# A change to a kernel

A Trainium2 kernel in raw Bass. Each change is traced through the code before it is run; then its result is given, and at the end why.

## The inputs

From the reference program:

~~~python
D_MODEL = 1024
BATCH = 1
SEQ = 128
DEPTH = 2
DEC_BATCH = 1
DEC_SEQ = 512
PAST_LEN = 256
GRID_W = 64
N_EVEN = (DEPTH + 1) // 2
N_ODD = DEPTH // 2
N_MOD = 9
D_FF = 2816
EPS = 1e-6
ROPE_BASE = 10000.0
NEG = -1e30
MLA_HEADS = 8
MLA_NOPE = 64
MLA_ROPE = 32
MLA_QK = MLA_NOPE + MLA_ROPE
MLA_V = 64
MLA_Q_LORA = 256
MLA_KV_LORA = 128
M_HEADS = 4
M_DK = 64
M_DV = 128
M_CHUNK = 128
S_HEADS = 16
S_KV_HEADS = 4
S_GROUP = S_HEADS // S_KV_HEADS
S_HEAD_DIM = 64
S_WINDOW = 128
S_BLOCK = 128
DENSE_Q_BLOCK = 128
DENSE_SWEEP_KEYS = 2048
EVEN_SPLITS = (MLA_Q_LORA, MLA_KV_LORA, MLA_ROPE, M_HEADS * M_DK, M_HEADS * M_DK, M_HEADS * M_DV, M_HEADS * M_DV, 4 * M_HEADS)
EVEN_SPLIT_IDX = tuple(int(v) for v in np.cumsum(EVEN_SPLITS)[:-1])
EVEN_IN = sum(EVEN_SPLITS)
EVEN_MIX = MLA_HEADS * MLA_V + M_HEADS * M_DV
ODD_IN = (S_HEADS + 2 * S_KV_HEADS) * S_HEAD_DIM
ODD_MIX = S_HEADS * S_HEAD_DIM
kernel_name = 'hybrid_mla_mlstm_swa_flow_step'
~~~

The reference program's inputs, by name, type and shape:

~~~text
x_prompt: float32 [1, 128, 1024]
x_sample: float32 [1, 512, 1024]
cache_mla_ckv: float32 [1, 1, 256, 128]
cache_mla_krope: float32 [1, 1, 256, 32]
state_mlstm_C: float32 [1, 1, 2, 4, 64, 128]
state_mlstm_n: float32 [1, 1, 2, 4, 64]
state_mlstm_m: float32 [1, 1, 2, 4]
cache_swa_k: float32 [1, 1, 4, 256, 64]
cache_swa_v: float32 [1, 1, 4, 256, 64]
c: float32 [1, 1024]
c_ctx: float32 [1024]
ada_w: float32 [2, 1024, 9216]
ada_b: float32 [2, 9216]
norm_g: float32 [2, 6, 1024]
ffn_w_gate: float32 [2, 2, 1024, 2816]
ffn_w_up: float32 [2, 2, 1024, 2816]
ffn_w_down: float32 [2, 2, 2816, 1024]
even_w_in: float32 [1, 1024, 1968]
mla_g_qa: float32 [1, 256]
mla_g_kva: float32 [1, 128]
mla_w_qb: float32 [1, 256, 768]
mla_w_kvb: float32 [1, 128, 1024]
mlstm_gate_b: float32 [1, 16]
mlstm_g_out: float32 [1, 512]
even_w_out: float32 [1, 1024, 1024]
odd_w_in: float32 [1, 1024, 1536]
swa_sink: float32 [1, 16]
odd_w_out: float32 [1, 1024, 1024]
~~~

## The kernel

This version passes the check below. Parts that the changes do not touch are left out, as marked.

~~~python
from contextlib import ExitStack
import concourse.bass as bass
from concourse import mybir
F32 = mybir.dt.float32
F32R = mybir.dt.float32r
BF16 = mybir.dt.bfloat16
ACT = mybir.ActivationFunctionType
ALU = mybir.AluOpType
AX = mybir.AxisListType
P = 128
D = 1024
KT = D // P
CTX, LAT = 128, 512
T = CTX + LAT
TH = T // 2
PAST = 256
FF = 2816
FT = FF // P
NMOD = 9
# ... lines 20 to 22 left out
MLA_QK = NOPE + ROPE
M_HEADS, M_DK, M_DV = 4, 64, 128
CHUNKS = T // P
S_HEADS, KV_HEADS, HEAD = 16, 4, 64
KEYS = CTX + PAST + LAT
# ... lines 28 to 35 stand in the diff
    for lay in range(2):
        out = []
        for h in range((MLA_HEADS, KV_HEADS)[lay]):
            for ns in (((-1, 0),), ((-1, 0), (1,), (2,), (3,)))[lay]:
                step = []
# ... lines 41 to 52 left out
def build(nc, io, upto=6):
    with ExitStack() as ctx:
        def sb(name, shape, dt=F32):
            return ctx.enter_context(nc.sbuf_tensor(name, shape, dt))
        def sem(name):
            return ctx.enter_context(nc.semaphore(name))
        xT = sb("xT", [P, KT, T])
# ... lines 60 to 62 left out
        ones = sb("ones", [P, P])
        eps_col = sb("eps_col", [P, 1])
        mods = sb("mods", [P, 2 * NMOD * KT, 2])
# ... lines 66 to 68 left out
        neg_sink = sb("neg_sink", [P, 2 * S_HEADS])
        gains = sb("gains", [P, 8])
        row_bias = sb("row_bias", [P, 3])
        m_in = sb("m_in", [P, 8])
        one_col = sb("one_col", [P, 1])
        ident = sb("ident", [P, P])
        causal = sb("causal", [P, 2, P])
        ones_r = sb("ones_r", [P, P], F32R)
        ident_b = sb("ident_b", [P, P], BF16)
        causal_b = sb("causal_b", [P, 2, 4, P], BF16)
        sink_half = sb("sink_half", [P, 3, 64])
# ... lines 80 to 98 stand in the diff
            hx_lo = fsb("hx_lo", [P, KT, T], F32R)
            tmp = fsb("tmp", [P, 2, T])
            silu_g = tmp
# ... lines 102 to 107 stand in the diff
            ssq = scope.enter_context(nc.sbuf_tensor("ssq", [P, T], F32))
        with ExitStack() as scope:
            def esb(name, shape, dt=F32, s=scope):
                return s.enter_context(nc.sbuf_tensor(name, shape, dt))
            for name in ("below_hx_hi", "below_hx_lo"):
# ... lines 113 to 160 left out
        with ExitStack() as scope:
            for name, shape in (("past_y", [P, KT, T]), ("past_sq", [P, 2, T]), ("past_ssq", [P, T])):
                scope.enter_context(nc.sbuf_tensor(name, shape, F32))
# ... lines 164 to 168 left out
        with ExitStack() as scope:
            scope.enter_context(nc.sbuf_tensor("hx_hi_mla", [P, KT // 2, T], F32))
# ... lines 171 to 174 left out
            scope.enter_context(nc.sbuf_tensor("hx_rest", [P, KT, T], F32))
            with ExitStack() as part:
                diag_e = part.enter_context(nc.sbuf_tensor("diag_e", [P, 4, 4, P], F32R))
            with ExitStack() as part:
                g_inter = part.enter_context(nc.sbuf_tensor("g_inter", [P, 2, LAT], F32))
                floor_m = part.enter_context(nc.sbuf_tensor("floor_m", [P, 2, LAT], F32))
        in_loaded, x_loaded, out_stored = sem("in_loaded"), sem("x_loaded"), sem("out_stored")
        mix_loaded, mix_loaded2, mix_loaded3 = sem("mix_loaded"), sem("mix_loaded2"), sem("mix_loaded3")
        const_ready, attn_const = sem("const_ready"), sem("attn_const")
# ... lines 184 to 193 stand in the diff
        xsq_ready, xsq_used, rstd_ready = sem("xsq_ready"), sem("xsq_used"), sem("rstd_ready")
        pre_ready, hxhi_ready, hx_ready = sem("pre_ready"), sem("hxhi_ready"), sem("hx_ready")
        proj_done = sem("proj_done")
        lora_sq, lora_sum, lora_rstd, lora_ready = sem("lora_sq"), sem("lora_sum"), sem("lora_rstd"), sem("lora_ready")
        built, built_act, built_dve = sem("built"), sem("built_act"), sem("built_dve")
        odd_swap, odd_rope = sem("odd_swap"), sem("odd_rope")
        rounded, s_ready, max_done = sem("rounded"), sem("s_ready"), sem("max_done")
        diag_ready, sink_arg, sink_exp, sink_ready = sem("diag_ready"), sem("sink_arg"), sem("sink_exp"), sem("sink_ready")
        st_ready, p_ready, pv_done = sem("st_ready"), sem("p_ready"), sem("pv_done")
        o_ready, o_scaled, ohi_done, o_done = sem("o_ready"), sem("o_scaled"), sem("ohi_done"), sem("o_done")
        gate_rows, gate_act, rows_ready = sem("gate_rows"), sem("gate_act"), sem("rows_ready")
        turn_ready, turn_act, ml_filled = sem("turn_ready"), sem("turn_act"), sem("ml_filled")
        m_ready, kq_ready, decay_arg, decay_ready = sem("m_ready"), sem("kq_ready"), sem("decay_arg"), sem("decay_ready")
        weigh_ready, gain_ready, state_ready = sem("weigh_ready"), sem("gain_ready"), sem("state_ready")
        numden_ready, head_done = sem("numden_ready"), sem("head_done")
# ... lines 209 to 215 stand in the diff
            chained[chain.name] = chained.get(chain.name, 0) + 1
# ... lines 217 to 222 stand in the diff
            return tile.rearrange("p (n t) -> p n t", n=2)
        def split_hi(act, c, slot, tiles, wait_used=True):
            act.wait_ge(raw_ready[slot], (c // 2) * 16 + 16 if isinstance(c, int) else c * 8 + (16 - 8 * slot))
            if wait_used:
                act.wait_ge(w_used, c - 1)
            nc.scalar.copy(w_hi[:, slot, 0:tiles * P], w_raw[:, slot, 0:tiles * P]).then_inc(hi_done, 1)
        def split_lo(dve, c, slot, tiles, wait_used=True):
            dve.wait_ge(hi_done, c + 1)
            if wait_used:
                dve.wait_ge(w_used, c - 1)
            nc.vector.tensor_tensor(w_lo[:, slot, 0:tiles * P], w_raw[:, slot, 0:tiles * P],
                                    w_hi[:, slot, 0:tiles * P], ALU.subtract).then_inc(lo_done, 1)
        def mod_col(layer, idx, k, cond_i):
            j = (layer * NMOD + idx) * KT + k
            return mods[:, j, cond_i:cond_i + 1]
        SUBS = []
        for layer in range(2):
            SUBS += [dict(kind="ffn", f=2 * layer, layer=layer, idx=0), dict(kind="mix", layer=layer, idx=3),
                     dict(kind="ffn", f=2 * layer + 1, layer=layer, idx=6)]
# ... lines 242 to 248 stand in the diff
            gu0 += FT if s["kind"] == "ffn" else 0
        block = ctx.enter_context(nc.Block())
        BUILD = [("kr", 0), ("gi", 0), ("gf", 0)]
        for h in range(MLA_HEADS):
# ... lines 253 to 278 left out
        def pe_attention(pe, layer):
# ... lines 280 to 346 left out
            def block_values(g, j):
# ... lines 348 to 359 left out
                out, last = ps[:, 6 + g["g"] % 2, 0:width], j == g["keys"] - 1
                cols = slice(64 * (h % 2), 64 * (h % 2) + P)
# ... lines 362 to 372 left out
            blocks = []
# ... lines 374 to 394 left out
        def act_attention(act, layer):
# ... lines 396 to 398 left out
            def round_output(g):
                act.wait_ge(o_scaled, g["g"] + 1)
                dst, src = mixed(hx_hi, g, outs)
# ... lines 402 to 443 left out
        def dve_attention(dve, layer):
# ... lines 445 to 447 left out
            def diagonal(out, column, slot, size=4):
                shape = (P, size, P)
# ... lines 450 to 474 left out
            def low_output(g):
                dve.wait_ge(ohi_done, g["g"] + 1)
                dst, src = mixed(hx_lo, g, outs)
                nc.vector.tensor_tensor(dst, src, mixed(hx_hi, g, outs)[0].bitcast(F32),
                                        ALU.subtract).then_inc(o_done, 1)
            def scaled_output(g):
                r, width, par = g["r"], g["size"] * P, g["g"] % 2
# ... lines 482 to 509 left out
        def pe_mixer(pe, s):
            if s["layer"] == 1:
# ... lines 512 to 526 left out
                last = SWA_GROUPS[-1]
# ... lines 528 to 591 left out
            def first(u):
# ... lines 593 to 615 left out
            for u, (head, d) in enumerate(ML_UNITS):
# ... lines 617 to 630 left out
                for b, (h, _, c) in enumerate(ml_blocks(ML_UNITS[u])):
                    cols = slice(b * P, (b + 1) * P)
                    for which in range(2):
                        part = slice(which * P, (which + 1) * P)
# ... lines 635 to 650 left out
        def act_mixer(act, s):
# ... lines 652 to 720 left out
            for h in range(M_HEADS):
                act.wait_ge(hm_f, h + 1)
                nc.scalar.copy(hx_hi[:, 4 + h, :], hm[:, h, :]).then_inc(hm_hi, 1)
        def dve_mixer(dve, s):
            if s["layer"] == 1:
                dve.wait_ge(proj_done, 16 + 12)
                dve.wait_ge(mix_loaded, 16 * (9 + 5))
                for t in range(10):
                    dve.wait_ge(odd_swap, t + 1)
                    nc.vector.tensor_tensor(turned[:, t % 2, :], ps[:, 4 + t % 4, :], rope_o[:, 1, :], ALU.mult)
                    link(dve, dve_chain, nc.vector.tensor_tensor(po[:, t, CTX:T], po[:, t, CTX:T], rope_o[:, 0, :], ALU.mult))
                    nc.vector.tensor_tensor(po[:, t, CTX:T], po[:, t, CTX:T], turned[:, t % 2, :],
                                            ALU.add).then_inc(odd_rope, 1)
                nc.vector.memset(v_new[:, :, :, 1, :], 1.0)
# ... lines 735 to 740 stand in the diff
                nc.vector.scalar_tensor_tensor(out=pa[:, j, :], in0=pa[:, j, :], scalar=gains[:, j:j + 1],
                                               in1=y[:, 3, :], op0=ALU.mult, op1=ALU.mult).then_inc(lora_ready, 1)
            nc.vector.scalar_tensor_tensor(out=ckv_keys[:, 0:CTX], in0=pa[:, 2, 0:CTX], scalar=gains[:, 2:3],
                                           in1=y[:, 4, 0:CTX], op0=ALU.mult, op1=ALU.mult)
            nc.vector.scalar_tensor_tensor(out=ckv_keys[:, CTX + PAST:KEYS], in0=pa[:, 2, CTX:T], scalar=gains[:, 2:3],
                                           in1=y[:, 4, CTX:T], op0=ALU.mult, op1=ALU.mult).then_inc(lora_ready, 1)
# ... lines 747 to 781 left out
            def seen(row, d, c):
                if d == 0:
                    return rows[0:M_HEADS, row, c * P:(c + 1) * P], rows[0:M_HEADS, row, (c + 1) * P - 1:(c + 1) * P]
                part = rows[32:32 + M_HEADS, row, c * P:(c + 1) * P]
# ... lines 786 to 817 left out
            def weights(u):
                (head, d), rs, blocks = ML_UNITS[u], ml_rows(ML_UNITS[u]), ml_blocks(ML_UNITS[u])
                dve.wait_ge(m_ready, u + 1)
                for b, (h, d_b, c) in enumerate(blocks):
                    cols, row = slice(b * P, (b + 1) * P), 32 * d_b + h
# ... lines 823 to 833 left out
                for b, (h, d_b, c) in enumerate(blocks):
                    last = (b + 1) * P - 1 if d_b == 0 else b * P
# ... lines 836 to 838 left out
            def states(u):
# ... lines 840 to 848 left out
                for j in range(3):
                    c, nxt = order[j], order[j + 1]
                    last = c * P - 1 if d == 0 else (c - 1) * P
# ... lines 852 to 894 left out
            for h in range(M_HEADS):
                dve.wait_ge(hm_hi, h + 1)
                nc.vector.tensor_tensor(hx_lo[:, 4 + h, :], hm[:, h, :], hx_hi[:, 4 + h, :].bitcast(F32),
                                        ALU.subtract).then_inc(mix_ready, 1)
        def sp_mixer_loads(sp, s):
            sp.wait_ge(w_used, s["chunk"])
            if s["layer"] == 0:
                sp.dma_start(w_qb[:], io["w_qb"]).then_inc(mix_loaded, 16)
                for h in range(MLA_HEADS):
                    sp.dma_start(kh[NOPE:MLA_QK, h, CTX:CTX + PAST], io["krope_old"]).then_inc(mix_loaded, 16)
            else:
                for e in range(2):
                    sp.dma_start(v_old[:, :, :, 2 * e, :], io["v_old"][:, e]).then_inc(mix_loaded, 16)
                for dst, name in ((k_old, "k_old"), (rope_o, "rope_o"), (swap_o, "swap_o")):
                    sp.dma_start(dst[:], io[name]).then_inc(mix_loaded, 16)
        def sp_mixer_loads2(sp, s):
            sp.wait_ge(w_used, s["chunk"] + 2 * s["tiles_in"])
            if s["layer"] == 0:
                for dst, name in ((rope_e, "rope_e"), (swap_e, "swap_e"), (pick_rows, "pick_rows"), (w_kvb, "w_kvb")):
                    sp.dma_start(dst[:], io[name]).then_inc(mix_loaded2, 16)
                sp.dma_start(ckv_keys[:, CTX:CTX + PAST], io["ckv_old"]).then_inc(mix_loaded2, 16)
                sp.wait_ge(lora_ready, 3)
                sp.dma_start(io["out_ckv"], ckv_keys[:, 0:CTX]).then_inc(out_stored, 16)
                sp.dma_start(io["out_krope"], pm[NOPE:MLA_QK, PM_GATES, 0:CTX]).then_inc(out_stored, 16)
                sp.wait_ge(o_done, len(MLA_GROUPS))
                sp.dma_start(onehot[0:ROWS], io["onehot"]).then_inc(mix_loaded3, 16)
                sp.dma_start(state0[:], io["state0"]).then_inc(mix_loaded3, 16)
                sp.wait_ge(head_done, len(ML_UNITS))
                sp.dma_start(io["out_state"], state_out[:]).then_inc(out_stored, 16)
                sp.dma_start(io["out_m"], m_in[0:ROWS, 6:7]).then_inc(out_stored, 16)
            else:
                sp.wait_ge(proj_done, 16 + 12)
# ... lines 927 to 958 stand in the diff
                            load(2 * b + (chunk + q), q, ffn_dn[f, b, q], 11)
                    chunk += 2 * KT
                else:
                    name = ("even", "odd")[s["layer"]]
                    for q in range(2):
                        load(chunk + q, q, io[name + "_in"][q], 8)
# ... lines 965 to 972 left out
                    with sp.Fori(1, KT // 2) as b:
                        for q in range(2):
                            load(2 * b + (chunk + q), q, io[name + "_out"][2 * b + q], 8)
                    chunk += KT
            for k in range(KT):
                sp.wait_ge(x_ready[k % 2], KT // 2 * (len(SUBS) - 1) + k // 2 + 1)
                sp.dma_start(io["y"][:, k, :], xT[:, k, :]).then_inc(out_stored, 16)
# ... lines 980 to 1018 stand in the diff
                def rms(count, sums, value):
                    act.wait_ge(sums, value)
                    link(act, act_chain, nc.scalar.activation(halves(rstd[:]), bank_pair(0), ACT.Ln,
                                                              bias=eps_col[:, 0:1], scale=1.0 / D))
                    nc.scalar.activation(rstd[:], rstd[:], ACT.Exp, scale=-0.5).then_inc(rstd_ready, 1)
                gate0 = (s["layer"] * NMOD + s["idx"] + 2) * KT
# ... lines 1025 to 1029 left out
                def squares(n):
                    for k in range(KT):
                        if n == 0:
                            act.wait_ge(x_loaded, 16 * KT)
                        else:
                            act.wait_ge(x_ready[k % 2], KT // 2 * (n - 1) + k // 2 + 1)
                        if KT * n + k >= 2:
                            act.wait_ge(xsq_used, KT * n + k - 1)
# ... lines 1038 to 1043 stand in the diff
                        last = nc.scalar.activation(hx_hi[:, k, a:b], tmp[:, k % 2, a:b], ACT.Identity,
                                                    bias=mod_col(s["layer"], s["idx"], k, ci))
                    last.then_inc(hxhi_ready, 1)
                if s["kind"] == "ffn":
                    g0 = s["gu0"]
                    def gu_block(m, par, next_tiles, chunk=chunk, g0=g0):
                        for q in (2, 3):
                            split_hi(act, 2 * m + (chunk + q), q % 2, next_tiles)
                        act.wait_ge(w_used, 2 * m + (chunk + 2))
                        nc.scalar.activation(halves(silu_g[:, par, :]), bank_pair(2 * par),
                                             ACT.Silu).then_inc(silu_done, 1)
                        act.wait_ge(mul_done, m + (g0 + 1))
                        nc.scalar.copy(halves(hh_hi[:, m, :]), bank_pair(2 * par + 1)).then_inc(hhi_done, 1)
                    with act.Fori(0, FT // 2 - 1) as i:
                        for par in range(2):
                            gu_block(2 * i + par, par, 8)
# ... lines 1060 to 1065 stand in the diff
                                split_hi(act, 2 * b + (chunk + q), q % 2, next_tiles)
                        act.wait_ge(w_used, 2 * b + (chunk + 2))
                        evacuate_gated(y, b, 2 * par, gate0)
                        act.wait_ge(ssq_done, b + ((KT + 1) * n + 1))
                        nc.scalar.activation(halves(sq[:, par, :]), bank_pair(2 * par),
# ... lines 1071 to 1105 left out
                            act.wait_ge(ssq_done, t + ((KT + 1) * n + 1))
                            nc.scalar.activation(halves(sq_m[:, t % 2, :]), bank_pair(2 * (b % 2) + q),
                                                 ACT.Square).then_inc(sq_ready, 1)
                    chunk += KT
# ... lines 1110 to 1116 stand in the diff
            chained[dve_chain.name] = 1
# ... lines 1118 to 1166 stand in the diff
                dve.wait_ge(rstd_ready, 2 * n + 1)
                def scaled(k):
                    if k >= 2:
                        dve.wait_ge(hx_ready, KT * n + k - 1)
                    for ci, (a, b) in enumerate(GROUPS):
                        last = nc.vector.scalar_tensor_tensor(out=tmp[:, k % 2, a:b], in0=xT[:, k, a:b],
                                                              scalar=mod_col(s["layer"], s["idx"] + 1, k, ci),
                                                              in1=rstd[:, a:b], op0=ALU.mult, op1=ALU.mult)
                    last.then_inc(pre_ready, 1)
                def low(k):
                    dve.wait_ge(hxhi_ready, KT * n + k + 1)
                    for ci, (a, b) in enumerate(GROUPS):
                        last = nc.vector.scalar_tensor_tensor(out=hx_lo[:, k, a:b], in0=tmp[:, k % 2, a:b],
# ... lines 1180 to 1182 left out
                    last.then_inc(hx_ready, 1)
                scaled(0)
                for k in range(1, KT):
                    scaled(k)
                    low(k - 1)
# ... lines 1188 to 1196 stand in the diff
                        dve.wait_ge(hhi_done, m + (g0 + 1))
# ... lines 1198 to 1208 stand in the diff
                        if next_tiles:
                            for q in (2, 3):
                                split_lo(dve, 2 * b + (chunk + q), q % 2, next_tiles)
                        dve.wait_ge(sq_ready, b + (KT * n + 1))
                        dve.wait_ge(ssq_done, b + ((KT + 1) * n + 1))
                        nc.vector.tensor_tensor(ssq[:], ssq[:], sq[:, par, :], ALU.add).then_inc(ssq_done, 1)
# ... lines 1215 to 1220 left out
                else:
# ... lines 1222 to 1227 left out
                    for b in range(KT // 2):
# ... lines 1229 to 1234 left out
                        for q in range(2):
# ... lines 1236 to 1238 left out
                            nc.vector.tensor_tensor(ssq_m[:], ssq_m[:], sq_m[:, t % 2, :], ALU.add).then_inc(ssq_done, 1)
# ... lines 1240 to 1242 left out
                def scaled_y(k):
                    nc.vector.tensor_tensor(yb[:, k, :], yb[:, k, :], rstd[:], ALU.mult).then_inc(y_scaled, 1)
                def added(k):
                    dve.wait_ge(y_scaled, KT * n + k + 1)
                    nc.vector.tensor_tensor(xT[:, k, :], xT[:, k, :], yb[:, k, :], ALU.add).then_inc(x_ready[0], 1)
# ... lines 1248 to 1252 left out
        def _(pool):
            for n, s in enumerate(SUBS):
# ... lines 1255 to 1258 left out
                    nc.gpsimd.memset(vaug[:, :, :, P:], 1.0).then_inc(ml_filled, 1)
                yb = y if s["kind"] == "ffn" else y_m
                for k in range(1, KT, 2):
                    pool.wait_ge(y_scaled, KT * n + k + 1)
                    nc.gpsimd.tensor_tensor(xT[:, k, :], xT[:, k, :], yb[:, k, :], ALU.add).then_inc(x_ready[1], 1)
# ... lines 1264 to 1299 stand in the diff
                for w, a in ((wh, hi), (wh, lo), (wl, hi)):
                    for h in range(2):
                        last = nc.tensor.matmul(ps[:, out_bank + h, 0:TH], w, a[:, k, h * TH:(h + 1) * TH],
                                                start=(start and w is wh and a is hi), stop=(stop and w is wl))
                return last
            def product(out_bank, q, hi, lo, k0, tiles, first, last_chunk):
                for t in range(tiles):
                    last = tile_product(out_bank, q, hi, lo, t, k0 + t, first and t == 0, last_chunk and t == tiles - 1)
                last.then_inc(w_used, 1)
            def first_products(chunk, ready):
                pe.wait_ge(lo_done, chunk + 2)
                for t in range(KT):
                    pe.wait_ge(*ready(t))
                    for q in range(2):
                        last = tile_product(2 * q, q, hx_hi, hx_lo, t, t, t == 0, t == KT - 1)
                        if t == KT - 1:
                            last.then_inc(w_used, 1)
            chunk = 0
            for si, s in enumerate(SUBS):
                n = si
                for k in range(KT):
                    pe.wait_ge(xsq_ready, KT * n + k + 1)
                    for h in range(2):
                        last = nc.tensor.matmul(ps[:, h, 0:TH], ones[:], tmp[:, k % 2, h * TH:(h + 1) * TH],
                                                start=(k == 0), stop=(k == KT - 1))
                    last.then_inc(xsq_used, 1)
                pe.wait_ge(rstd_ready, 2 * n + 1)
                if s["kind"] == "ffn":
                    g0 = s["gu0"]
                    def gu_block(m, par, wait_free=True, chunk=chunk, g0=g0, n=n):
                        for q in range(2):
                            pe.wait_ge(lo_done, 2 * m + (chunk + q + 1))
                            if q == 0 and wait_free:
                                pe.wait_ge(block_free, m + (g0 - 1))
                            product(4 * par + 2 * q, q, hx_hi, hx_lo, 0, 8, True, True)
# ... lines 1335 to 1364 left out
                    pe.wait_ge(proj_done, 16 * s["layer"] + 2 * s["tiles_in"])
# ... lines 1366 to 1381 left out
                for h in range(2):
                    last = nc.tensor.matmul(ps[:, h, 0:TH], ones[:], sums[:, h * TH:(h + 1) * TH],
                                            start=True, stop=True)
                last.then_inc(msq_ready, 1)
def lay_out(inp):
    import numpy as np
    f = {k: np.asarray(v) for k, v in inp.items()}
# ... lines 1389 to 1404 stand in the diff
    w = f["ffn_w_down"].reshape(4, 2, 11, P, KT, P).transpose(0, 4, 1, 3, 2, 5)
    out["ffn_dn"] = c(w).reshape(4, KT, 2, P, SLOT)
    def tiles(w):
        n = w.shape[1] // P
        return c(w.reshape(KT, P, n, P).transpose(2, 1, 0, 3)).reshape(n, P, KT * P)
# ... lines 1410 to 1496 left out
def kernel(**inputs):
# ... lines 1498 to 1501 left out
    io = {k[3:]: nc.dram_tensor(k, v.shape, mybir.dt.from_np(v.dtype), kind="ExternalInput").ap()
          for k, v in arrays.items()}
    for name, shape in OUTS.items():
        io[name] = nc.dram_tensor("res_" + name, shape, F32, kind="ExternalOutput").ap()
# ... lines 1506 to 1508 left out
~~~

## The check

Each version is built for the chip and then run in the instruction-level simulator with its race detector on. The run must end, and the outputs must be finite and agree with the reference within bounds. A version can fail by a data race, a semaphore race, a deadlock, NaN or inf, wrong values, a read of memory that it has not written, or a refusal by the build. The simulator fills memory that was never written with NaN and refuses most reads of bytes that still belong to an earlier tile.

## Change 1, to the kernel above

~~~diff
--- before.py
+++ after.py
@@ -28,8 +28,9 @@
 NEG = -1e30
 ROWS = 36
 PM_GATES, PM_Q, PM_K, PM_V, PM_O = 0, 1, 3, 5, 9
-ADA_GROUPS = 2 * NMOD * D // 512
-ADA_SLOTS = 4
+ADA_FIRST = 2 * KT
+ADA_RING = 4
+ADA_PLAN = {0: (0, 56, 16), 1: (56, 104, 16), 2: (104, 128, 12)}
 GROUPS = ((0, CTX), (CTX, T))
 def attention_plan(layer):
     steps, g, u, b = [], 0, 0, 0
@@ -80,19 +81,6 @@
         neg_m = sb("neg_m", [P, 4, 4], F32R)
         ps = ctx.enter_context(nc.psum_tensor("ps", [P, 8, 512], F32))
         with ExitStack() as scope:
-            def asb(name, shape, dt=F32):
-                return scope.enter_context(nc.sbuf_tensor(name, shape, dt))
-            cond = asb("cond", [P, KT, 2])
-            cond_silu = asb("cond_silu", [P, KT, 2])
-            cond_hl = asb("cond_hl", [P, KT, P], F32R)
-            mod_rows = asb("mod_rows", [P, 2, 512])
-            pick = asb("pick", [P, 2])
-            ada_bias = asb("ada_bias", [P, 2 * NMOD * KT, 2])
-            norm_g = asb("norm_g", [P, 2, 6, KT])
-            ada_raw = asb("ada_raw", [P, ADA_SLOTS, KT, 512])
-            ada_hi = asb("ada_hi", [P, 2, KT, 512], F32R)
-            ada_lo = asb("ada_lo", [P, 2, KT, 512], F32R)
-        with ExitStack() as scope:
             def fsb(name, shape, dt=F32):
                 return scope.enter_context(nc.sbuf_tensor(name, shape, dt))
             hx_hi = fsb("hx_hi", [P, KT, T], F32R)
@@ -102,6 +90,18 @@
             with ExitStack() as inner:
                 hh_hi = inner.enter_context(nc.sbuf_tensor("hh_hi", [P, FT, T], F32R))
                 hh_lo = inner.enter_context(nc.sbuf_tensor("hh_lo", [P, FT, T], F32R))
+                ada_top = inner.enter_context(nc.sbuf_tensor("ada_top", [P, D], F32))
+            with ExitStack() as inner:
+                def hsb(name, shape):
+                    return inner.enter_context(nc.sbuf_tensor(name, shape, F32))
+                first_a = hsb("first_a", [P, 10, D])
+                ring_a = hsb("ring_a", [P, 3, D])
+                hsb("hh_hi_end", [P, 768])
+                first_b = hsb("first_b", [P, 10, D])
+                cond_b = hsb("cond_b", [P, 2, D])
+                ada_junk = hsb("ada_junk", [P, D])
+                ada_bias = hsb("ada_bias", [P, 2 * NMOD * KT])
+                norm_g = hsb("norm_g", [P, 2, 6, KT])
         with ExitStack() as scope:
             y = scope.enter_context(nc.sbuf_tensor("y", [P, KT, T], F32))
             sq = scope.enter_context(nc.sbuf_tensor("sq", [P, 2, T], F32))
@@ -184,10 +184,10 @@
         act_chain, dve_chain = sem("act_chain"), sem("dve_chain")
         raw_ready = [sem("raw_ready0"), sem("raw_ready1")]
         hi_done, lo_done, w_used = sem("hi_done"), sem("lo_done"), sem("w_used")
-        cond_act, cond_ready = sem("cond_act"), sem("cond_ready")
-        ada_loaded = [sem(f"ada_loaded{q}") for q in range(ADA_SLOTS)]
-        ada_hi_done, ada_lo_done, ada_used = sem("ada_hi_done"), sem("ada_lo_done"), sem("ada_used")
-        row_ready, col_ready, mod_added, mods_ready = sem("row_ready"), sem("col_ready"), sem("mod_added"), sem("mods_ready")
+        cond_loaded, cond_ready, mods_ready = sem("cond_loaded"), sem("cond_ready"), sem("mods_ready")
+        first_loaded = [sem(f"first_loaded{q}") for q in range(4)]
+        ada_loaded = [sem(f"ada_loaded{q}") for q in range(ADA_RING)]
+        first_used, ada_used = sem("first_used"), sem("ada_used")
         silu_done, mul_done, hhi_done, block_free = sem("silu_done"), sem("mul_done"), sem("hhi_done"), sem("block_free")
         sq_ready, ssq_done, msq_ready, y_scaled = sem("sq_ready"), sem("ssq_done"), sem("msq_ready"), sem("y_scaled")
         x_ready = [sem("x_ready_even"), sem("x_ready_odd")]
@@ -209,7 +209,7 @@
         hm_sq, hm_sum, hm_ln, hm_rstd = sem("hm_sq"), sem("hm_sum"), sem("hm_ln"), sem("hm_rstd")
         hm_f, hm_hi, mix_ready = sem("hm_f"), sem("hm_hi"), sem("mix_ready")
         chained = {}
-        CONSTS = 9 * 16
+        CONSTS = 5 * 16
         N_OUT = 4 * (upto > 1) + (upto > 4)
         MLA_GROUPS, SWA_GROUPS = [sum(attention_plan(layer), []) for layer in range(2)]
         def link(eng, chain, ins):
@@ -217,6 +217,16 @@
             ins.then_inc(chain, 1)
             eng.wait_ge(chain, chained[chain.name])
         ada_w, ffn_gu, ffn_dn = io["ada_w"], io["ffn_gu"], io["ffn_dn"]
+        def ada_first(j):
+            return first_a[:, j, :] if j < 10 else first_b[:, j - 10, :]
+        def ada_ring(n):
+            r = n % ADA_RING
+            return ring_a[:, r, :] if r < 3 else ada_top[:]
+        def ada_share(f, m):
+            lo, hi, blocks = ADA_PLAN.get(f, (0, 0, 1))
+            if m >= blocks:
+                return range(0)
+            return range(lo + (hi - lo) * m // blocks, lo + (hi - lo) * (m + 1) // blocks)
         def bank_pair(i):
             return ps[:, 2 * i:2 * i + 2, 0:TH]
         def halves(tile):
@@ -242,7 +252,7 @@
         SUBS = SUBS[:upto]
         chunk0, gu0 = 0, 0
         for s in SUBS:
-            s.update(chunk=chunk0, gu0=gu0)
+            s.update(chunk=chunk0, gu0=gu0, n=SUBS.index(s))
             s["tiles_in"] = {"ffn": FT, "mix": 8 if s["layer"] == 0 else 6}[s["kind"]]
             s["blocks_out"] = KT if s["kind"] == "ffn" else KT // 2
             chunk0 += 2 * (s["tiles_in"] + s["blocks_out"])
@@ -735,6 +745,8 @@
                 nc.vector.memset(v_old[:, :, :, 1, :], 1.0)
                 dve_attention(dve, 1)
                 return
+            dve.wait_ge(in_loaded, CONSTS)
+            nc.vector.tensor_scalar(neg_sink[:, S_HEADS:], neg_sink[:, 0:S_HEADS], -HEAD ** 0.5, None, ALU.mult)
             nc.vector.memset(vtok[:, :, :, 1, :], 1.0)
             dve.wait_ge(lora_rstd, 1)
             for j in range(2):
@@ -927,32 +939,54 @@
                 sp.dma_start(io["out_kv"], po[:, 8:12, 0:CTX]).then_inc(out_stored, 16)
         @block.sync
         def _(sp):
-            for dst, name in ((cond, "cond"), (norm_g, "norm_g"), (ada_bias, "ada_b"), (pick, "pick"),
-                              (neg_sink[:, 0:S_HEADS], "sinks"), (gains, "gains"), (row_bias, "row_bias"), (ident, "ident"),
-                              (causal, "causal")):
-                sp.dma_start(dst if name == "sinks" else dst[:], io[name]).then_inc(in_loaded, 16)
+            def load_cond():
+                for dst, name in ((cond_b, "cond"), (ada_bias, "ada_b"), (norm_g, "norm_g")):
+                    sp.dma_start(dst[:], io[name]).then_inc(cond_loaded, 16)
+            def load_ada(n, wait=True):
+                if wait and n >= ADA_RING:
+                    sp.wait_ge(ada_used, n - ADA_RING + 1)
+                sp.dma_start(ada_ring(n), ada_w[ADA_FIRST + n]).then_inc(ada_loaded[n % ADA_RING], 16)
+            load_cond()
+            for j in range(ADA_FIRST):
+                if j == 4:
+                    for k in range(KT):
+                        sp.dma_start(xT[:, k, :], io["x"][:, k, :]).then_inc(x_loaded, 16)
+                sp.dma_start(ada_first(j), ada_w[j]).then_inc(first_loaded[j // 4], 16)
             def load(c, slot, src, tiles, wait=True):
                 if wait:
                     sp.wait_ge(lo_done, c - 1)
                 sp.dma_start(w_raw[:, slot, 0:tiles * P], src).then_inc(raw_ready[slot], 16)
-            for q in range(ADA_SLOTS):
-                sp.dma_start(ada_raw[:, q], ada_w[q]).then_inc(ada_loaded[q], 16)
-            for k in range(KT):
-                sp.dma_start(xT[:, k, :], io["x"][:, k, :]).then_inc(x_loaded, 16)
-            with sp.Fori(1, ADA_GROUPS // ADA_SLOTS) as i:
-                for q in range(ADA_SLOTS):
-                    sp.wait_ge(ada_lo_done, 8 * i + (2 * q - 6))
-                    sp.dma_start(ada_raw[:, q], ada_w[4 * i + q]).then_inc(ada_loaded[q], 16)
+            for q in range(2):
+                load(q, q, ffn_gu[0, 0, q], 8, wait=False)
+            for dst, name in ((neg_sink[:, 0:S_HEADS], "sinks"), (gains[:], "gains"), (row_bias[:], "row_bias"),
+                              (ident[:], "ident"), (causal[:], "causal")):
+                sp.dma_start(dst, io[name]).then_inc(in_loaded, 16)
             chunk = 0
             for s in SUBS:
                 if s["kind"] == "ffn":
                     f = s["f"]
-                    if chunk == 0:
-                        for q in range(2):
-                            load(q, q, ffn_gu[f, 0, q], 8, wait=False)
-                    with sp.Fori(int(chunk == 0), FT) as b:
-                        for q in range(2):
-                            load(2 * b + (chunk + q), q, ffn_gu[f, b, q], 8)
+                    if f in ADA_PLAN:
+                        lo, hi, blocks = ADA_PLAN[f]
+                        if f:
+                            for q in range(2):
+                                load(chunk + q, q, ffn_gu[f, 0, q], 8)
+                            sp.wait_ge(x_ready[0], KT // 2 * s["n"])
+                            sp.wait_ge(x_ready[1], KT // 2 * s["n"])
+                            load_cond()
+                        for n in range(lo, lo + ADA_RING):
+                            load_ada(n, wait=False)
+                        for b in range(1, FT + 2):
+                            if b < FT:
+                                for q in range(2):
+                                    load(2 * b + (chunk + q), q, ffn_gu[f, b, q], 8)
+                            if b >= 2:
+                                for n in ada_share(f, b - 2):
+                                    if n + ADA_RING < hi:
+                                        load_ada(n + ADA_RING)
+                    else:
+                        with sp.Fori(0, FT) as b:
+                            for q in range(2):
+                                load(2 * b + (chunk + q), q, ffn_gu[f, b, q], 8)
                     chunk += 2 * FT
                     with sp.Fori(0, KT) as b:
                         for q in range(2):
@@ -980,39 +1014,10 @@
             sp.wait_ge(out_stored, 16 * (KT + N_OUT))
         @block.scalar
         def _(act):
-            act.wait_ge(in_loaded, CONSTS)
-            act.wait_ge(const_ready, 1)
-            nc.scalar.copy(ones_r[:], ones[:]).then_inc(attn_const, 1)
-            nc.scalar.copy(ident_b[:], ident[:]).then_inc(attn_const, 1)
-            for i in range(4):
-                nc.scalar.copy(causal_b[:, :, i, :], causal[:]).then_inc(attn_const, 1)
-            nc.scalar.activation(cond_silu[:], cond[:], ACT.Silu).then_inc(cond_act, 1)
-            act.wait_ge(cond_act, 1)
-            act.wait_ge(cond_ready, 1)
-            nc.scalar.copy(cond_hl[:, :, 0:2], cond_silu[:]).then_inc(cond_act, 1)
-            def ada_split(g, q, peeled=False):
-                act.wait_ge(ada_loaded[q], 16 if peeled else 4 * g + (16 - 4 * q))
-                if not (peeled and q < 2):
-                    act.wait_ge(ada_used, g - 1)
-                for e in range(2):
-                    ks = slice(4 * e, 4 * e + 4)
-                    nc.scalar.copy(ada_hi[:, q % 2, ks, :], ada_raw[:, q, ks, :]).then_inc(ada_hi_done, 1)
-            def ada_rows(g, q, peeled=False):
-                act.wait_ge(ada_used, g + 1)
-                if not (peeled and q < 2):
-                    act.wait_ge(col_ready, g - 1)
-                nc.scalar.copy(mod_rows[:, q % 2, :], ps[:, q % 2, :]).then_inc(row_ready, 1)
-            for q in range(ADA_SLOTS):
-                ada_split(q, q, peeled=True)
-                if q:
-                    ada_rows(q - 1, q - 1, peeled=True)
-            with act.Fori(1, ADA_GROUPS // ADA_SLOTS) as i:
-                for q in range(ADA_SLOTS):
-                    ada_split(4 * i + q, q)
-                    ada_rows(4 * i + (q - 1), (q - 1) % 4)
-            ada_rows(ADA_GROUPS - 1, 3)
-            for q in range(2):
-                split_hi(act, q, q, 8, wait_used=False)
+            def silu_cond(i):
+                act.wait_ge(cond_loaded, 48 * (i + 1))
+                nc.scalar.activation(cond_b[:], cond_b[:], ACT.Silu).then_inc(cond_ready, 1)
+            silu_cond(0)
             chunk = 0
             for si, s in enumerate(SUBS):
                 n = si
@@ -1038,6 +1043,11 @@
                         nc.scalar.activation(tmp[:, k % 2, :], xT[:, k, :], ACT.Square).then_inc(xsq_ready, 1)
                 squares(n)
                 rms(2 * n, xsq_used, KT * (n + 1))
+                if n == 0:
+                    for q in range(2):
+                        split_hi(act, q, q, 8, wait_used=False)
+                if s["kind"] == "ffn" and 0 < s["f"] < len(ADA_PLAN):
+                    silu_cond(s["f"])
                 for k in range(KT):
                     act.wait_ge(pre_ready, KT * n + k + 1)
                     for ci, (a, b) in enumerate(GROUPS):
@@ -1060,6 +1070,13 @@
                     gu_block(FT - 2, 0, 8)
                     gu_block(FT - 1, 1, 11)
                     chunk += 2 * FT
+                    if n == 0:
+                        act.wait_ge(in_loaded, CONSTS)
+                        nc.scalar.copy(ones_r[:], ones[:]).then_inc(attn_const, 1)
+                        nc.scalar.copy(ident_b[:], ident[:]).then_inc(attn_const, 1)
+                        for i in range(4):
+                            nc.scalar.copy(causal_b[:, :, i, :], causal[:]).then_inc(attn_const, 1)
+                    act.wait_ge(mods_ready, min(s["f"], 2) + 2)
                     def dn_block(b, par, next_tiles, chunk=chunk, n=n, gate0=gate0):
                         if next_tiles:
                             for q in (2, 3):
@@ -1110,7 +1127,6 @@
                 rms(2 * n + 1, msq_ready, n + 1)
         @block.vector
         def _(dve):
-            nc.vector.memset(cond_hl[:].bitcast(F32), 0.0).then_inc(cond_ready, 1)
             nc.vector.memset(ones[:], 1.0).then_inc(const_ready, 1)
             nc.vector.memset(eps_col[:], EPS).then_inc(const_ready, 1)
             nc.vector.memset(sink_half[:], 0.0).then_inc(dve_chain, 1)
@@ -1118,49 +1134,43 @@
             dve.wait_ge(dve_chain, 1)
             nc.vector.memset(sink_half[:, 1, :], 1.0)
             nc.vector.memset(one_col[:], 1.0).then_inc(const_ready, 1)
-            dve.wait_ge(cond_act, 2)
-            nc.vector.tensor_tensor(cond_hl[:, :, 2:4], cond_silu[:], cond_hl[:, :, 0:2].bitcast(F32),
-                                    ALU.subtract).then_inc(cond_ready, 1)
-            def ada_split(g, q):
-                for e in range(2):
-                    dve.wait_ge(ada_hi_done, 2 * g + (e + 1))
-                    ks = slice(4 * e, 4 * e + 4)
-                    nc.vector.tensor_tensor(ada_lo[:, q % 2, ks, :], ada_raw[:, q, ks, :],
-                                            ada_hi[:, q % 2, ks, :].bitcast(F32), ALU.subtract).then_inc(ada_lo_done, 1)
-            def ada_add(g, q):
-                dve.wait_ge(col_ready, g + 1)
-                cols = ps[:, 2 + q % 2, 0:8].rearrange("p (j c) -> p j c", c=2)
-                nc.vector.tensor_tensor(mods[:, bass.ds(4 * g, 4), :], cols, ada_bias[:, bass.ds(4 * g, 4), :],
-                                        ALU.add).then_inc(mod_added, 1)
-            dve.wait_ge(in_loaded, CONSTS)
-            for q in range(ADA_SLOTS):
-                ada_split(q, q)
-                if q >= 2:
-                    ada_add(q - 2, q)
-            with dve.Fori(1, ADA_GROUPS // ADA_SLOTS) as i:
-                for q in range(ADA_SLOTS):
-                    ada_split(4 * i + q, q)
-                    ada_add(4 * i + (q - 2), q)
-            for q in range(2):
-                ada_add(ADA_GROUPS - 2 + q, q)
+            def ada_column(tile, j, used, n):
+                if n:
+                    dve.wait_ge(used, n)
+                for ci, product in ((0, ada_junk[:]), (1, tile)):
+                    ins = nc.vector.scalar_tensor_tensor(out=product, in0=tile, scalar=1.0, in1=cond_b[:, ci, :],
+                                                         op0=ALU.mult, op1=ALU.mult, accum_out=mods[:, j, ci:ci + 1])
+                ins.then_inc(used, 1)
+            def ada_step(n):
+                dve.wait_ge(ada_loaded[n % ADA_RING], (n // ADA_RING + 1) * 16)
+                ada_column(ada_ring(n), ADA_FIRST + n, ada_used, n)
+            def finished(layer, sub, first, last):
+                j = (layer * NMOD + 3 * sub) * KT
+                cols = slice(j + first * KT, j + last * KT)
+                shape = (P, (last - first) * KT, 2)
+                link(dve, dve_chain, nc.vector.tensor_tensor(mods[:, cols, :], mods[:, cols, :],
+                                                             ada_bias[:, cols].unsqueeze(2).broadcast_to(shape), ALU.add))
+                for ci in range(2):
+                    if first <= 1 < last:
+                        c = slice(j + KT, j + 2 * KT)
+                        ins = nc.vector.scalar_tensor_tensor(out=mods[:, c, ci], in0=mods[:, c, ci], scalar=1.0,
+                                                             in1=norm_g[:, layer, 2 * sub, :], op0=ALU.add, op1=ALU.mult)
+                    if last == 3:
+                        c = slice(j + 2 * KT, j + 3 * KT)
+                        ins = nc.vector.scalar_tensor_tensor(out=mods[:, c, ci], in0=mods[:, c, ci],
+                                                             scalar=1.0 if sub == 1 else 0.5,
+                                                             in1=norm_g[:, layer, 2 * sub + 1, :],
+                                                             op0=ALU.mult, op1=ALU.mult)
+                return ins
+            dve.wait_ge(cond_ready, 1)
+            for j in range(ADA_FIRST):
+                dve.wait_ge(first_loaded[j // 4], 64)
+                ada_column(ada_first(j), j, first_used, j)
+            dve.wait_ge(first_used, ADA_FIRST)
+            finished(0, 0, 0, 2).then_inc(mods_ready, 1)
+            dve.wait_ge(mods_ready, 1)
             for q in range(2):
                 split_lo(dve, q, q, 8, wait_used=False)
-            dve.wait_ge(mod_added, ADA_GROUPS)
-            nc.vector.tensor_scalar(neg_sink[:, S_HEADS:], neg_sink[:, 0:S_HEADS], -HEAD ** 0.5, None, ALU.mult)
-            for layer in range(2):
-                for sub in range(3):
-                    for ci in range(2):
-                        j = (layer * NMOD + 3 * sub + 1) * KT
-                        last = nc.vector.scalar_tensor_tensor(out=mods[:, j:j + KT, ci], in0=mods[:, j:j + KT, ci],
-                                                              scalar=1.0, in1=norm_g[:, layer, 2 * sub, :],
-                                                              op0=ALU.add, op1=ALU.mult)
-                        j += KT
-                        last = nc.vector.scalar_tensor_tensor(out=mods[:, j:j + KT, ci], in0=mods[:, j:j + KT, ci],
-                                                              scalar=1.0 if sub == 1 else 0.5,
-                                                              in1=norm_g[:, layer, 2 * sub + 1, :],
-                                                              op0=ALU.mult, op1=ALU.mult)
-            last.then_inc(mods_ready, 1)
-            dve.wait_ge(mods_ready, 1)
             chunk = 0
             for si, s in enumerate(SUBS):
                 n = si
@@ -1188,9 +1198,11 @@
                 low(KT - 1)
                 if s["kind"] == "ffn":
                     g0 = s["gu0"]
-                    def gu_block(m, par, next_tiles, chunk=chunk, g0=g0):
-                        for q in (2, 3):
-                            split_lo(dve, 2 * m + (chunk + q), q % 2, next_tiles)
+                    def gu_block(m, par, next_tiles, chunk=chunk, g0=g0, between=()):
+                        split_lo(dve, 2 * m + (chunk + 2), 0, next_tiles)
+                        for j in between:
+                            ada_step(j)
+                        split_lo(dve, 2 * m + (chunk + 3), 1, next_tiles)
                         dve.wait_ge(silu_done, m + (g0 + 1))
                         nc.vector.tensor_tensor(bank_pair(2 * par + 1), bank_pair(2 * par + 1),
                                                 halves(silu_g[:, par, :]), ALU.mult).then_inc(mul_done, 1)
@@ -1198,11 +1210,33 @@
                         nc.vector.tensor_tensor(halves(hh_lo[:, m, :]), bank_pair(2 * par + 1),
                                                 halves(hh_hi[:, m, :]).bitcast(F32),
                                                 ALU.subtract).then_inc(block_free, 1)
-                    with dve.Fori(0, FT // 2 - 1) as i:
-                        for par in range(2):
-                            gu_block(2 * i + par, par, 8)
-                    gu_block(FT - 2, 0, 8)
-                    gu_block(FT - 1, 1, 11)
+                    if s["f"] in ADA_PLAN:
+                        if s["f"]:
+                            dve.wait_ge(cond_ready, s["f"] + 1)
+                        for m in range(FT):
+                            share = ada_share(s["f"], m)
+                            gu_block(m, m % 2, 8 if m < FT - 1 else 11, between=share[0:2])
+                            for j in share[2:]:
+                                ada_step(j)
+                            if m + 1 == ADA_PLAN[s["f"]][2]:
+                                dve.wait_ge(ada_used, ADA_PLAN[s["f"]][1])
+                                if s["f"] == 0:
+                                    finished(0, 0, 2, 3)
+                                    finished(0, 1, 0, 3)
+                                    ins = finished(0, 2, 0, 3)
+                                elif s["f"] == 1:
+                                    finished(1, 0, 0, 3)
+                                    ins = finished(1, 1, 0, 3)
+                                else:
+                                    ins = finished(1, 2, 0, 3)
+                                ins.then_inc(mods_ready, 1)
+                                dve.wait_ge(mods_ready, s["f"] + 2)
+                    else:
+                        with dve.Fori(0, FT // 2 - 1) as i:
+                            for par in range(2):
+                                gu_block(2 * i + par, par, 8)
+                        gu_block(FT - 2, 0, 8)
+                        gu_block(FT - 1, 1, 11)
                     chunk += 2 * FT
                     nc.vector.memset(ssq[:], 0.0).then_inc(ssq_done, 1)
                     def dn_block(b, par, next_tiles, chunk=chunk, n=n):
@@ -1264,36 +1298,6 @@
         @block.tensor
         def _(pe):
             pe.wait_ge(const_ready, 2)
-            pe.wait_ge(cond_ready, 2)
-            def ada_products(g, q, peeled=False):
-                if not (peeled and q < 2):
-                    pe.wait_ge(row_ready, g - 1)
-                for k in range(KT):
-                    if k % 4 == 0:
-                        pe.wait_ge(ada_lo_done, 2 * g + (k // 4 + 1))
-                    for part in (ada_hi, ada_lo):
-                        last = nc.tensor.matmul(ps[:, q % 2, :], cond_hl[:, k, :], part[:, q % 2, k, :],
-                                                start=(k == 0 and part is ada_hi),
-                                                stop=(k == KT - 1 and part is ada_lo))
-                last.then_inc(ada_used, 1)
-            def ada_columns(g, q, peeled=False):
-                pe.wait_ge(row_ready, g + 1)
-                if not (peeled and q < 2):
-                    pe.wait_ge(mod_added, g - 1)
-                for j in range(4):
-                    last = nc.tensor.matmul(ps[:, 2 + q % 2, 2 * j:2 * j + 2], mod_rows[:, q % 2, j * P:(j + 1) * P],
-                                            pick[:], start=True, stop=True)
-                last.then_inc(col_ready, 1)
-            for q in range(ADA_SLOTS):
-                ada_products(q, q, peeled=True)
-                if q:
-                    ada_columns(q - 1, q - 1, peeled=True)
-            with pe.Fori(1, ADA_GROUPS // ADA_SLOTS) as i:
-                for q in range(ADA_SLOTS):
-                    ada_products(4 * i + q, q)
-                    ada_columns(4 * i + (q - 1), (q - 1) % 4)
-            ada_columns(ADA_GROUPS - 1, 3)
-            pe.wait_ge(mod_added, ADA_GROUPS)
             def tile_product(out_bank, q, hi, lo, t, k, start, stop):
                 wh = w_hi[:, q, t * P:(t + 1) * P]
                 wl = w_lo[:, q, t * P:(t + 1) * P]
@@ -1389,16 +1393,11 @@
     c = np.ascontiguousarray
     x = np.concatenate([f["x_prompt"][0], f["x_sample"][0]], 0)
     out = {"x": c(x.T.reshape(KT, P, T).transpose(1, 0, 2))}
-    out["cond"] = c(np.stack([f["c_ctx"], f["c"][0]], -1).reshape(KT, P, 2).transpose(1, 0, 2))
+    out["cond"] = c(np.broadcast_to(np.stack([f["c_ctx"], f["c"][0]]), (P, 2, D)))
     out["norm_g"] = c(f["norm_g"].reshape(2, 6, KT, P).transpose(3, 0, 1, 2))
-    b = f["ada_b"].reshape(2 * NMOD * KT, P).T
-    out["ada_b"] = c(np.stack([b, b], -1))
-    pick = np.zeros((P, 2), np.float32)
-    pick[[0, 2], 0] = 1
-    pick[[1, 3], 1] = 1
-    out["pick"] = pick
-    w = f["ada_w"].reshape(2, KT, P, ADA_GROUPS // 2, 512).transpose(0, 3, 2, 1, 4)
-    out["ada_w"] = c(w).reshape(ADA_GROUPS, P, KT, 512)
+    out["ada_b"] = c(f["ada_b"].reshape(2 * NMOD * KT, P).T)
+    w = f["ada_w"].reshape(2, D, NMOD * KT, P).transpose(0, 2, 3, 1)
+    out["ada_w"] = c(w).reshape(2 * NMOD * KT, P, D)
     def gu(w):
         return w.reshape(4, KT, P, FT, P).transpose(0, 3, 2, 1, 4)
     out["ffn_gu"] = c(np.stack([gu(f["ffn_w_gate"]), gu(f["ffn_w_up"])], 2)).reshape(4, FT, 2, P, 1024)
~~~

### Trace

1. Hunks in order.
- Constants: ADA_FIRST=16, ADA_RING=4, and ADA_PLAN with (0,56,16), (56,104,16), (104,128,12).
- SBUF: the ada scope goes. `ada_top` comes after `hh_lo`. `first_a`, `ring_a`, `first_b`, `cond_b`, `ada_junk`, `ada_bias` and `norm_g` overlay `hh_hi`/`hh_lo`.
- Semaphores: 13 go and 13 come. CONSTS becomes 80.
- Helpers `ada_first`, `ada_ring`, `ada_share`, and `s["n"]`.
- DVE mixer: wait on `in_loaded`, and the `neg_sink` product.
- SP: new load order, ffn loads unrolled for f=0..2.
- ACT: `silu_cond`, first splits after `rms`, constant copies after the gate/up loop, wait on `mods_ready`.
- DVE: modulation as 1024-long dot products with `accum_out`, `finished`, steps inside `gu_block`.
- PE: modulation products removed. Host: new layouts of cond, ada_b, ada_w.

2. Overlay bytes. `hh_hi` is 22*640*4=56320. `first_a` 40960 + `ring_a` 12288 + pad 3072 = 56320, an exact match. In `hh_lo`: 40960 + 8192 + 4096 + 576 + 384 = 54208, under 56320. Blocks are 2560 bytes, so `first_a` covers hh_hi[0..15] and `ring_a` begins at block 16. `cond_b` begins at hh_lo[16], and `norm_g` ends inside block 21.

3. Is there room for `ada_top`? The ffn arena grows from 46080+112640=158720 to 162816. The printed fixed tiles are xT 20480, ones 512, eps 4, mods 1152, neg_sink through one_col 208, ident 512, causal 1024, ones_r 512, ident_b 256, causal_b 2048, sink_half 768 and neg_m 64, in all 27540. Three weight tiles of at least 2*1408*4=11264 add 33792 and give 61332. The sum is 224148 of 229376 (224 KiB), before `rstd` (2560 if it is fixed) and other left-out tiles. The old sum, 220052, already exceeds 212992, so this build does not hold back the 16 KiB scratch. About 2.6 KB remains for unseen tiles, which are left out; no overflow is shown.

4. First columns. Three DMAs give `cond_loaded` 48 and ACT waits 48. `first_loaded[j // 4]` gets four increments of 16 and DVE waits 64. `first_used` goes 0..16, each column waiting for j. `finished(0, 0, 0, 2)` runs after `first_used` 16 and adds bias on columns 0..15. `link` waits before the (1+scale)*gain on columns 8..15, and `mods_ready` reaches 1. Columns 0..7 are the shifts ACT reads after `pre_ready`. The bias and gain tiles are ordered through `cond_ready`.

5. Is `scalar_tensor_tensor` legal in place? `out=tile` and `in0=tile` have the same pattern, one element each, and `ada_junk` takes the other product. All operands are SBUF fp32 at partition 0. The next column waits for the previous one's increment, so `ada_junk` is not overwritten early. The first (ci=0) reader of the tile precedes the ci=1 writer, and nothing is read back. `accum_out` as an add over the free axis is taken from its use; the Trainium skill does not say which operation this builder form applies.

6. Does ACT lose its `const_ready` wait before reading `eps_col`? `rms(0)` waits for `xsq_used`, which PE raises after `pe.wait_ge(const_ready, 2)`, reached with the eps memset. PE's banks 0 and 1 have no earlier users now that the ada products are gone.

7. Who now orders `ident`, `gains` and `causal`? Five DMAs give 80. ACT waits for that before the down blocks. PE enters the mixer after `xsq_ready` of n=1, behind that ACT wait. DVE waits at the head of `dve_mixer`, before `gains` is read. `neg_sink`'s second half is written in layer 0 and serves layer 1's heads.

8. Ring counts. f=0 loads 0..3 unwaited; `load_ada(n)` waits for `ada_used` n-3, so column n-4 is finished. The step waits for (n//4+1)*16: n=0 gives 16, n=55 gives 224, n=127 gives 512. Slot 0 receives n=0,4,...,56, so starting f=1 at 56 keeps the count (56//4+1=15). One load per slot semaphore is in flight.

9. Can SP and DVE block each other? Shares for f=0: m=0 is 0..2, m=1 is 3..6, m=15 is 52..55. DVE block m=1 needs chunk 4 and columns 3..6. SP step b=2 loads chunks 4 and 5 (waits for `lo_done` 3 and 4, met by block 0), then columns 4..6 on `ada_used` 1..3, also block 0. In general n-4 lies below share m since a share has at most 4, so it is issued by SP step m+1. A middle trip, m=8, is 28..30 and needs 24..26 used, from block 7 or earlier. At the end b reaches 23, so share 21 is covered, and `n + ADA_RING < hi` stops at hi. f=1 has three per block and f=2 two; both meet the bound.

10. Does a hh write reach ring or cond bytes too early? For f=0, blocks 0..15 touch only first_a/first_b, finished at `first_used` 16. After m=15 DVE waits for `ada_used` 56, runs `finished`, and waits for `mods_ready` 2. ACT's hh_hi[16] waits for `mul_done` of block 16, which DVE issues later. f=2 finishes at m=11, earlier still.

11. Coverage: 16+56=72 is all of layer 0; +48=120 is layer 1 subs 0 and 1; +24=144 is sub 2. The `finished` calls match these ranges. ACT waits for min(f,2)+2 = 2,3,4,4 against totals 2,3,4,4. Gate columns 16..23 are ready before the down blocks.

12. Reload for f=1 and f=2. SP issues the first two chunks, which the previous sub's last blocks prefetch, then waits for both `x_ready` at 4*n. f=1 has n=2, so 8; f=2 has n=3, so 12. The earlier sub's completion needs no later SP load. `silu_cond` waits for 96 and 144, DVE for `cond_ready` 2 and 3. Does that also cover the mixer's output DMAs out of overlaid tiles (`ckv_keys`, `pm`, `state_out`)? Their addresses and any wait on `out_stored` before reuse are in left-out lines, so this stays unproved either way.

13. Host layout: ada_w becomes (144, P, D), row p of column j holding the weights of feature 128j+p. cond is (2, D) broadcast to P, index 0 the context, as in GROUPS. These agree with the kernel shapes. `SUBS.index(s)` compares distinct dicts.

14. Weighing: no printed line gives a fault. The riskiest new access is the f=1 DMA into `cond_b` and the ring, closed for compute engines by `sp.wait_ge(x_ready[0], KT // 2 * s["n"])` and its twin. The leftover doubts are the SBUF total with `ada_top` and the mixer's output DMAs. The forecast is a pass.

Verdict before the run: it passes the check (chance of passing: 73 in 100).

### Result

The version passed the check. It also gave the right result on a Trainium2 chip.

## Why change 1 passed

A near version failed with a data race:

~~~text
RaceCondition: Single-core race (core 0)
READ(first_a) without proper synchronization with prior op WRITE(first_a) which is DVE instruction #6, but this READ is only synchronized with DVE instructions through #3.
Prior Instruction I-3303 : DVE TensorScalarPtr wait:S[first_loaded0]>=64 out=[dt.float32@first_a_set:[[10240, 128], [1, 1024]], dt.float32@mods_set:[[288, 128], [1, 1]]] in=[dt.float32@first_a_set:[[10240, 128], [1, 1024]], 1, dt.float32@cond_b_set:[[2048, 128], [1, 1024]]] op0=AluOpType.mult reverse0=False op1=AluOpType.mult reverse1=False apply_transpose=False is_tensor_scalar_addr=False is_scalar_tensor_tensor=True is_tensor_tensor_scan=False negate_second_output=False 
[cut]
~~~

From that version to this one (the hunks that bear on the fault; 3 others are left out):

~~~diff
--- before.py
+++ after.py
@@ -100,5 +100,5 @@
                 first_b = hsb("first_b", [P, 10, D])
                 cond_b = hsb("cond_b", [P, 2, D])
-                ring_b = hsb("ring_b", [P, 1, D])
+                ada_junk = hsb("ada_junk", [P, D])
                 ada_bias = hsb("ada_bias", [P, 2 * NMOD * KT])
                 norm_g = hsb("norm_g", [P, 2, 6, KT])
@@ -1135,12 +1135,14 @@
             nc.vector.memset(sink_half[:, 1, :], 1.0)
             nc.vector.memset(one_col[:], 1.0).then_inc(const_ready, 1)
-            def ada_column(tile, j, used):
-                for ci in range(2):
-                    ins = nc.vector.scalar_tensor_tensor(out=tile, in0=tile, scalar=1.0, in1=cond_b[:, ci, :],
+            def ada_column(tile, j, used, n):
+                if n:
+                    dve.wait_ge(used, n)
+                for ci, product in ((0, ada_junk[:]), (1, tile)):
+                    ins = nc.vector.scalar_tensor_tensor(out=product, in0=tile, scalar=1.0, in1=cond_b[:, ci, :],
                                                          op0=ALU.mult, op1=ALU.mult, accum_out=mods[:, j, ci:ci + 1])
                 ins.then_inc(used, 1)
             def ada_step(n):
                 dve.wait_ge(ada_loaded[n % ADA_RING], (n // ADA_RING + 1) * 16)
-                ada_column(ada_ring(n), ADA_FIRST + n, ada_used)
+                ada_column(ada_ring(n), ADA_FIRST + n, ada_used, n)
             def finished(layer, sub, first, last):
                 j = (layer * NMOD + 3 * sub) * KT
@@ -1164,5 +1166,5 @@
             for j in range(ADA_FIRST):
                 dve.wait_ge(first_loaded[j // 4], 64)
-                ada_column(ada_first(j), j, first_used)
+                ada_column(ada_first(j), j, first_used, j)
             dve.wait_ge(first_used, ADA_FIRST)
             finished(0, 0, 0, 2).then_inc(mods_ready, 1)
~~~

The easiest place to break was `ada_column`, which takes two dot products from one weight tile. Now ci=0 writes its product to `ada_junk[:]`. Only ci=1 writes `tile`, and no later product reads it before a DMA refills it. `dve.wait_ge(used, n)`, with `dve.wait_ge(first_used, ADA_FIRST)` between the first columns and the ring's, orders each column after the one before, so reuse of `ada_junk` is covered.

The near version wrote `out=tile` for both values of ci. The ci=1 product then read bytes that ci=0 had just written, with no wait between. The message fits: the DVE instructions before the loop are the memsets of `ones`, `eps_col` and `sink_half` (#1 to #3), then the `sink_half` slice and `one_col` (#4, #5). #6 is therefore the first product into `first_a`, and `dve.wait_ge(dve_chain, 1)` covers only through #3. The printed part of the message does not name the reader, but the only later product that reads `first_a[:, 0, :]` is the ci=1 product of column 0.

The deciding rule is in the Trainium skill's VectorE page as well as in the message: the DRAIN does not make a same-engine read-after-write safe. By the code, even an ordered near version would sum weight × context cond × latent cond for ci=1, a wrong value (not run). `ada_junk` takes the 4096 bytes that `ring_b` held; the ring of this version has four slots, and the near version's count is not printed.

The trace in hindsight. The forecast was right. Step 5 decided it: the ci=0 product goes to `ada_junk`, the ci=1 write to the tile comes last, "nothing is read back", and each column waits for the one before. Step 14 named the reload of `cond_b` and the ring as the riskiest access, while the near run points to the pair in step 5, which was closed as well. The space total in step 3 and the mixer's output DMAs in step 12 rested on left-out lines; the result shows that the build fits and that no race was reported there. Step 5 took the add of `accum_out` from its use; the right values bear that out.

To carry over. When a fused multiply-and-accumulate also writes its product, check whether the next instruction reads the tile just overwritten: same-engine order does not cover that read, and even a wait would leave it the product instead of the weights.
